# A change to a kernel

A Trainium2 kernel in Tile. Each change is traced through the code before it is run; then its result is given, and at the end why.

## The inputs

From the reference program:

~~~python
D_MODEL = 1024
BATCH = 1
SEQ = 512
DEPTH = 1
D_CONV = D_MODEL // 2
CONV_WIDTH = 31
M_INNER = D_MODEL // 2
M_HEADS = 4
M_HEAD_DIM = M_INNER // M_HEADS
QK_CONV_WIDTH = 4
CHUNK = 64
N_GROUPS = 4
E_PER_GROUP = 8
N_EXPERTS = N_GROUPS * E_PER_GROUP
TOP_K = 2
D_EXPERT = D_MODEL // 2
EXPERT_ROWS = 128
RMS_EPS = 1e-6
LN_EPS = 1e-5
IN_WIDTHS = (D_CONV, D_CONV, M_INNER, M_INNER, M_INNER, M_INNER, M_HEADS, M_HEADS, D_MODEL, D_MODEL)
D_IN = 2 * D_CONV + 4 * M_INNER + 2 * M_HEADS + 2 * D_MODEL
DEPTH_2 = 2
N_A_LAYERS = DEPTH_2 // 2
N_B_LAYERS = DEPTH_2 - N_A_LAYERS
A_HEADS = 8
A_DK = 128
A_DV = 128
A_CONV = 4
A_CHUNK = 64
A_QK = A_HEADS * A_DK
A_V = A_HEADS * A_DV
A_IN = 2 * A_QK + 2 * A_V + 2 * A_HEADS
B_HEADS = 16
B_KV_HEADS = 4
B_GROUP = B_HEADS // B_KV_HEADS
B_DH = 64
B_WINDOW = 128
B_BLOCK = 128
FFN_DIM = 2816
FFN_CONV = 3
EPS = 1e-6
_drawn_inputs = setup_inputs
def setup_inputs(seed=0):
    out = dict(first_inputs(seed))
    for name, value in second_inputs(seed + 1).items():
        if name != "x":
            out[name + "_2"] = value
    return out
def setup_inputs(seed=0):
    import zlib
    import numpy as np
    out = dict(_drawn_inputs(seed))
    spreads = {}
    factors = {'g_norm1': 6.671,
     'conv_dw_b': 5.256,
     'conv_ln_g': 8.0,
     'conv_ln_b': 6.669,
     'qk_conv_b': 7.338,
     'm_norm_g': 8.0,
     'g_norm2': 3.239,
     'b_rg': 8.0,
     'b_re': 8.0,
     'kv_norm_2': 3.631,
     'kv_b_2': 3.668,
     'b_norm_2': 6.147,
     'b_b_q_2': 8.0,
     'b_b_o_2': 9.834,
     'f_conv_b_2': 2.992,
     'b_sinks_2': 7.7}
    for name, (base, spread) in spreads.items():
        noise = np.random.default_rng([zlib.crc32(name.encode()), seed]).standard_normal(out[name].shape)
        drawn = base * np.exp(spread * noise) if base else spread * noise
        out[name] = __import__('jax').numpy.asarray(drawn.astype(out[name].dtype))
    for name, factor in factors.items():
        out[name] = (out[name] * factor).astype(out[name].dtype)
    return out
~~~

## The kernel

This version passes the check below. Parts that the changes do not touch are left out, as marked.

~~~python
from contextlib import ExitStack
import numpy as np
import concourse.bass as bass
import concourse.tile as tile
from concourse import mybir
from concourse.masks import make_identity
F32 = mybir.dt.float32
F32R = mybir.dt.float32r
I32 = mybir.dt.int32
U8 = mybir.dt.uint8
ACTF = mybir.ActivationFunctionType
ALU = mybir.AluOpType
AX = mybir.AxisListType
PSUM = bass.MemoryType.PSUM
DRAM = bass.MemoryType.DRAM
T = 512
NT = 4
D = 1024
KD = 8
EPS = 1e-6
WAITS = (24, 13)
class Net:
    def __init__(self, ctx, tc, a):
        self.ctx, self.tc, self.nc, self.a = ctx, tc, tc.nc, a
        self.pools = {}
        self.n = 0
        self.later = []
# ... lines 28 to 31 left out
        self.pools[name] = p
        return p
    def tl(self, pool, tag, shape, dt=F32, bufs=None):
        self.n += 1
        kw = {} if bufs is None else {"bufs": bufs}
        return self.pools[pool].tile(shape, dt, tag=tag, name=f"{tag}_{self.n}", **kw)
    def act(self, dt=F32, shape=(128, T)):
        return self.tl("act", "act", list(shape), dt)
    def small(self, shape, dt=F32, tag="small"):
        n = 1
        for x in shape[1:]:
            n *= x
        if n >= 24:
            return self.act(dt, shape)
        return self.tl("small", f"{tag}{shape[1:]}{dt}", list(shape), dt)
    def const(self, name, shape, dt=F32):
        return self.pools["cst"].tile(list(shape), dt, name=name, tag=name)
# ... lines 49 to 56 left out
        self.ident = self.const("ident", [128, 128])
# ... lines 58 to 65 left out
        nc.scalar.copy(out=self.pick, in_=z)
# ... lines 67 to 70 left out
    def wk_ps(self):
        return self.tl("ps", "wk", [128, T], F32, bufs=self.n_wk)
# ... lines 73 to 83 left out
        self.nc.scalar.copy(out=hi, in_=src)
        self.nc.vector.tensor_tensor(out=lo, in0=src, in1=hi.bitcast(F32), op=ALU.subtract)
    def split_act(self, src, scale=None):
# ... lines 87 to 95 left out
        for _ in self.dense_steps(p, w, x, first, last, off):
# ... lines 97 to 100 left out
        mm = self.nc.tensor.matmul
# ... lines 102 to 114 left out
        for _ in self.rsqrt_steps(y, x, n, scale, eps):
# ... lines 116 to 138 left out
    def colsums(self, p, src, first=True, last=True, c0=0):
        for i in range(NT):
            self.nc.tensor.matmul(out=p[:, c0 + i:c0 + i + 1], lhsT=src[:, i * 128:(i + 1) * 128], rhs=self.ones,
                                  start=first and i == 0, stop=last and i == NT - 1)
    def sumsq(self, p, hs, gain=None, c0=0, first=True, last=True, direct=False):
        nc = self.nc
        acc = None
        for k, h in enumerate(hs):
            sq = self.act()
# ... lines 148 to 150 left out
            elif k == 0:
                acc = sq
# ... lines 153 to 166 left out
        self.nc.scalar.copy(out=rb, in_=pb)
# ... lines 168 to 173 left out
    def rms_later(self, hs, gain, done, waits, eps=EPS):
# ... lines 175 to 177 left out
        acc, x = None, []
        for k, h in enumerate(hs):
            x.append(self.split_act(h, gain[:, k:k + 1]))
            sq = self.act()
            nc.scalar.activation(out=sq, in_=h, func=ACTF.Square)
            if acc is None:
                acc = sq
# ... lines 185 to 202 left out
        self.later = [(0, part(total, j, i)) for j in range(2) for i in range(NT)] + [(0, part(row, i)) for i in range(NT)]
        self.later[0] = waits[0], self.later[0][1]
        self.later[8] = waits[1], self.later[8][1]
        return x
    def tick(self):
        if self.later:
            n, f = self.later[0]
            if n:
                self.later[0] = n - 1, f
            else:
                self.later.pop(0)
                f()
# ... lines 215 to 225 left out
        mm = self.nc.tensor.matmul
        mm(out=p[:2 * n], lhsT=wc[:, k], rhs=x[0], start=k == 0, stop=False)
        mm(out=p[:n], lhsT=wc[:, k, :n], rhs=x[1], start=False, stop=k == KD - 1)
# ... lines 229 to 231 left out
        nc.scalar.copy(out=t[:2 * n], in_=p[:2 * n])
# ... lines 233 to 251 left out
    def ffn(self, hs, gain, w_up, taps, bias, w_down):
# ... lines 253 to 255 left out
        for half in range(2):
            av, ps = [], []
# ... lines 258 to 308 left out
class Delta:
# ... lines 310 to 332 left out
    def rows(self, name, p, n):
# ... lines 334 to 336 left out
        nc.scalar.copy(out=t[0:n], in_=p[0:n])
# ... lines 338 to 346 left out
    def delta(self, combine, first, gf, w_head, taps, dtB, alogB, onorm, w_out):
        nc = self.nc
        mm = nc.tensor.matmul
# ... lines 350 to 360 left out
        x2, x = combine(use, norms)
# ... lines 362 to 369 left out
        on = []
# ... lines 371 to 409 left out
    def dl_decays(self, p, r, dtB, alogB):
        nc = self.nc
        mm = nc.tensor.matmul
# ... lines 413 to 430 left out
        pg = self.wk_ps()
        g2 = g.rearrange("p n h -> p (n h)")
        mm(out=pg[:, 0:32], lhsT=self.tri, rhs=g2, start=True, stop=True)
        mm(out=pg[:, 32:64], lhsT=self.ones.to_broadcast([128, 128]), rhs=g2, start=True, stop=True)
# ... lines 435 to 438 left out
        pr = self.wk_ps()
# ... lines 440 to 448 left out
    def softplus(self, x, shape):
# ... lines 450 to 460 left out
        acc = n()
        nc.vector.tensor_scalar(out=acc, in0=z2, scalar1=1.0 / 17, scalar2=None, op0=ALU.mult)
        for c in (15, 13, 11, 9, 7, 5, 3):
            b = n()
            nc.vector.scalar_tensor_tensor(out=b, in0=acc, scalar=1.0 / c, in1=z2, op0=ALU.add, op1=ALU.mult)
            acc = b
# ... lines 467 to 517 left out
    def dl_pre(self, s, h):
        nc = self.nc
        mm = nc.tensor.matmul
# ... lines 521 to 561 left out
        qd, ke = self.act(), eg
# ... lines 563 to 587 left out
    def dl_blocks(self, s):
        nc = self.nc
        mm = nc.tensor.matmul
# ... lines 591 to 603 left out
        mm(out=pN[:, :w], lhsT=self.blk, rhs=M[:, :w], start=True, stop=True)
        nc.scalar.copy(out=M[:, w:], in_=pN[:, :w])
# ... lines 606 to 609 left out
        for j in range(B - 1):
            x2 = tiny("blk_t")
# ... lines 612 to 620 left out
        mm = nc.tensor.matmul
# ... lines 622 to 628 left out
        nc.scalar.copy(out=Tm, in_=pT)
# ... lines 630 to 659 left out
        mm = nc.tensor.matmul
# ... lines 661 to 663 left out
        S = None
# ... lines 665 to 705 left out
class Attn:
# ... lines 707 to 720 left out
    def attn(self, hs, g_kv, g_q, w_k, b_k, w_v, bvB, w_q, b_q, sinkB, w_o, b_o):
        nc = self.nc
        mm = nc.tensor.matmul
# ... lines 724 to 733 left out
        qs, oT, new, held, raws, outs = {}, [], [], {}, {}, [0]
        def weights(src, m):
            if m % 2 == 0:
                raws[0] = self.raw(src(m // 2), 2048)
            return self.split_w(raws[0][:, (m % 2) * 1024:(m % 2) * 1024 + 1024], 1024)
# ... lines 739 to 855 left out
    def attn_scores(self, s, qs, kk, nsink, sinkB):
# ... lines 857 to 866 left out
        ps = []
# ... lines 868 to 927 left out
    def attn_out(self, s, oT):
# ... lines 929 to 931 left out
        for j in range(2):
            self.nc.tensor.transpose(out=pq[:, j * 128:j * 128 + 128], in_=s["o"][:, j * 128:j * 128 + 128],
                                     identity=self.ident)
# ... lines 935 to 941 left out
class Mixer:
# ... lines 943 to 955 left out
    def ada_part(self, w_ada, parts, cs, b_ada, mod):
        for i in parts:
            acc = self.tl("ada", "acc", [128, 1024], F32, 1)
# ... lines 959 to 966 left out
    def ada_first(self, w_ada, cs, b_ada, mod, g_norm1, g1, xs, ts):
        nc = self.nc
        total = None
        for k, h in enumerate(xs):
            sq = self.act()
# ... lines 972 to 979 left out
        acc = self.tl("ada", "acc", [128, 1024], F32, 1)
# ... lines 981 to 987 left out
        for _ in norm:
# ... lines 989 to 1067 left out
    def ml_gates(self, w8, x, bifB):
        nc = self.nc
        mm = nc.tensor.matmul
# ... lines 1071 to 1084 left out
        mm(out=pb[:, :16], lhsT=self.tri, rhs=f2(sp), start=True, stop=False)
        mm(out=pb[:, :16], lhsT=self.ones.to_broadcast([128, 128]), rhs=f2(c), start=False, stop=True)
# ... lines 1087 to 1090 left out
        pr = self.wk_ps()
# ... lines 1092 to 1094 left out
        nc.scalar.copy(out=ur[0:4], in_=pr[0:4])
        nc.vector.tensor_tensor_scan(out=M, data0=ur[0:4], data1=ur[0:4], initial=0.0, op0=ALU.max, op1=ALU.max)
        pm = self.wk_ps()
        for n in range(NT):
            nc.tensor.transpose(out=pm[:, n * 4:n * 4 + 4], in_=M[:, n * 128:n * 128 + 128],
                                identity=self.ident[0:4, 0:4])
# ... lines 1101 to 1107 left out
    def ml_proj(self, s, h, w_kqv, x, taps, bias):
        nc = self.nc
        for j in range(2):
            n = 2 - j
            w = self.raw(w_kqv(h, j), n * 1024)
            for e in range(n):
# ... lines 1114 to 1124 left out
                else:
                    pv = self.wk_ps()
                    for i in range(NT):
                        nc.tensor.transpose(out=pv[:, i * 128:i * 128 + 128], in_=z[:, i * 128:i * 128 + 128],
                                            identity=self.ident)
# ... lines 1130 to 1136 left out
    def ml_head(self, s, h, g, out):
        nc = self.nc
        mm = nc.tensor.matmul
# ... lines 1140 to 1143 left out
        for n in range(NT):
            uc = self.ml_u[:, n, h:h + 1]
            wt = self.act()
# ... lines 1147 to 1152 left out
            if n < 3:
                nc.scalar.activation(out=wt[:, n * 128 + 128:], in_=pM[:, n * 128 + 128:], func=ACTF.Exp,
                                     scale=-1.0, bias=uc)
# ... lines 1156 to 1210 left out
    def mixer(self, c):
# ... lines 1212 to 1216 left out
        xs, ts, x = [], [], []
# ... lines 1218 to 1238 left out
        ys, ya, hm, so, sga, sgb = [], [], [None] * 4, [], [], []
# ... lines 1240 to 1273 left out
        for k in range(KD):
            t = self.act()
            nc.sync.dma_start(out=t, in_=c["xT"][k])
            xr.append(t)
        x1 = []
        for f in range(KD):
# ... lines 1280 to 1287 left out
            x1.append(t)
            self.moe_feed(f, t)
        return x1, mod
NE = 32
RB, RS = 128, 64
NBIG, NFIX = 4, 2
GROUPS = [[0, 1], [2, 3]] + [list(range(s, s + 4)) for s in range(NBIG, NE, 4)]
WHOLE = (4, 2)
STEPS = {("u", 1): [("rows", 0), ("rows_out", 1)], ("u", 2): [("turn", 0), ("silu", 1), ("parts", 2)],
         ("u", 5): [("rows", 0), ("rows_out", 1)], ("u", 7): [("copies", 1)], ("d", 3): [("y", 1)]}
# ... lines 1298 to 1301 left out
class Moe:
    def mconst(self, name, shape, dt=F32):
        return self.pools["mcst"].tile(list(shape), dt, name=name, tag=name)
    def moe_prep(self, ph):
# ... lines 1306 to 1308 left out
        for name, n, pattern, base, ch in (("rev", NE, [[-1, NE]], NE, 0), ("slot", RB, [[1, RB]], -int(BIG), 0),
                                           ("tokv", NT, [[-256, NT]], int(FAR), -2), ("bonus", NE, [[-1, NE]], NE - 1, 0),
                                           ("step", NE, [[1, NE]], 0, 0)):
            c[name] = self.mconst(name, [128, n])
            nc.gpsimd.iota(c[name], pattern=pattern, base=base, channel_multiplier=ch, allow_small_or_imprecise_dtypes=True)
        self.rev, self.slot, self.tokv, self.bonus, self.step = (c[n] for n in ("rev", "slot", "tokv", "bonus", "step"))
        for e in range(NFIX):
            nc.vector.tensor_scalar(out=self.bonus[:, e:e + 1], in0=self.bonus[:, e:e + 1], scalar1=float(FIRST * (NFIX - e)),
                                    scalar2=None, op0=ALU.add)
        self.cap = self.mconst("cap", [128, NE])
        for e in range(NFIX):
            nc.gpsimd.memset(self.cap[:, e:e + 1], float(FIRST * (NFIX - e) + 32 * RB + 31))
        nc.gpsimd.memset(self.cap[:, NFIX:NBIG], float(32 * RB + 31))
        nc.gpsimd.memset(self.cap[:, NBIG:], float(32 * RS + 31))
        i4 = self.ident.rearrange("p (n e) -> p n e", n=NT)
        self.mod32, self.agree, self.col = self.mconst("mod32", [128, NE]), self.mconst("agree", [128, 128]), self.mconst("col", [128, 1])
        self.fold = self.mconst("fold", [128, RS])
        a3 = self.agree.rearrange("p (n e) -> p n e", n=NT)
        t = self.small([128, NT])
        nc.vector.tensor_reduce(out=self.mod32, in_=self.ident.rearrange("p (n e) -> p e n", n=NT), axis=AX.X, op=ALU.add)
        nc.vector.tensor_reduce(out=t, in_=i4, axis=AX.X, op=ALU.add)
        nc.vector.scalar_tensor_tensor(out=a3, in0=self.step.unsqueeze(1).to_broadcast([128, NT, NE]), scalar=1.0,
                                       in1=t.unsqueeze(2).to_broadcast([128, NT, NE]), op0=ALU.add, op1=ALU.mult)
        nc.vector.tensor_scalar(out=self.agree, in0=self.agree, scalar1=-1.0, scalar2=None, op0=ALU.add)
        m = self.mconst("mod32_step", [128, NE])
        nc.vector.tensor_tensor(out=m, in0=self.mod32, in1=self.step, op=ALU.mult)
# ... lines 1335 to 1341 stand in the diff
        gg = self.const("gain2", [128, KD])
        nc.vector.scalar_tensor_tensor(out=gg, in0=mod[:, 32:40], scalar=1.0, in1=g2, op0=ALU.add, op1=ALU.mult)
        self.wg = self.act(shape=[128, KD, 36])
        nc.vector.tensor_tensor(out=self.wg, in0=w_r, in1=gg.unsqueeze(2).to_broadcast([128, KD, 36]), op=ALU.mult)
        p = self.wk_ps()
        for k in range(KD):
            nc.tensor.matmul(out=p[:, :36], lhsT=mod[:, 24 + k:25 + k].to_broadcast([128, 128]), rhs=w_r[:, k],
                             start=k == 0, stop=k == KD - 1)
        self.rc = self.const("rc", [128, 36])
        nc.vector.tensor_tensor(out=self.rc, in0=p[:, :36], in1=brB, op=ALU.add)
        self.gg2, self.sh2, self.xT = gg, mod[:, 24:32], []
        self.lg = self.wk_ps()
    def moe_feed(self, k, x):
        nc = self.nc
        sq, xg = self.act(), self.act()
        nc.scalar.activation(out=sq, in_=x, func=ACTF.Square)
        nc.scalar.activation(out=xg, in_=x, func=ACTF.Copy, scale=self.gg2[:, k:k + 1])
# ... lines 1359 to 1361 left out
        if k == 0:
            self.sq = sq
        elif k < KD - 1:
            nc.vector.tensor_tensor(out=self.sq, in0=self.sq, in1=sq, op=ALU.add)
        if k == KD - 2:
            self.colsums(self.lg, self.sq, False, False, 144)
        elif k == KD - 1:
            self.colsums(self.lg, sq, False, True, 144)
        if k % 4 == 0:
            self.xT.append([self.act() for _ in range(NT)])
        p = self.wk_ps()
        for i in range(NT):
            nc.tensor.transpose(out=p[:, i * 128:i * 128 + 128], in_=xg[:, i * 128:i * 128 + 128], identity=self.ident)
        for i in range(NT):
            nc.scalar.copy(out=self.xT[k // 4][i][:, (k % 4) * 128:(k % 4) * 128 + 128], in_=p[:, i * 128:i * 128 + 128])
    def moe_rows(self, r, hT):
        for xs in self.xT:
            hT.append([])
            for i, x in enumerate(xs):
                hT[-1].append(self.split_act(x, r[:, i:i + 1]))
                yield
    def first_max(self, x, n, rev, m, o):
        nc = self.nc
        bc = lambda t: t.unsqueeze(2).to_broadcast([128, NT, n])
        rv = rev.unsqueeze(1).to_broadcast([128, NT, n])
        r = self.small([128, NT])
        e, s = (self.small([128, NT, n]) for _ in range(2))
# ... lines 1389 to 1398 left out
    def router(self, r, out):
        nc = self.nc
        mm = nc.tensor.matmul
# ... lines 1402 to 1408 left out
        gm, m0, m1 = (self.small([128, NT], tag="m") for _ in range(3))
        og = self.small([128, NT, 4])
        E1, E2, oh0, oh1 = (self.small([128, NT, NE]) for _ in range(4))
# ... lines 1412 to 1417 left out
        nc.vector.tensor_tensor(out=g8(E1), in0=g8(E),
                                in1=off.rearrange("p (n g) -> p n g", g=4).unsqueeze(3).to_broadcast([128, NT, 4, 8]),
# ... lines 1420 to 1431 left out
        mm(out=pp[:, :128], lhsT=self.stri, rhs=f2(OH), start=True, stop=False)
# ... lines 1433 to 1435 left out
        one = self.ones.to_broadcast([128, 128])
        mm(out=pp[:, :128], lhsT=one, rhs=f2(C)[:, :128], start=False, stop=True)
        mm(out=pp[:, 128:128 + NE], lhsT=one, rhs=C[:, NT], start=True, stop=True)
        q, kr = self.act(shape=[128, NT, NE]), self.act(shape=[128, NE])
        nc.vector.scalar_tensor_tensor(out=f2(q), in0=f2(OH), scalar=-BIG, in1=pp[:, :128], op0=ALU.mult, op1=ALU.add)
        nc.vector.scalar_tensor_tensor(out=kr, in0=pp[:, 128:128 + NE], scalar=32.0, in1=self.bonus, op0=ALU.mult, op1=ALU.add)
        ps = self.act()
        nc.scalar.copy(out=ps[:, :128], in_=pp[:, :128])
        out.update(G=G, gm=gm, m0=m0, m1=m1, oh=(oh0, oh1), pp=ps, q=q, kr=kr)
        self.q0 = q
        yield
    def gu_ps(self):
        return self.tl("ps", "gu", [128, T], F32, bufs=4)
    def by_place(self, t):
        p, u = self.gu_ps(), self.act(shape=[128, 128])
        self.nc.tensor.transpose(out=p[:, :128], in_=t, identity=self.ident)
        self.nc.scalar.copy(out=u, in_=p[:, :128])
        self.nc.tensor.matmul(out=p[:, 128:256], lhsT=u, rhs=self.perm, start=True, stop=True)
        return p[:, 128:256]
    def moe_order(self, q, kr, **_):
# ... lines 1456 to 1461 left out
        self.perm = self.mconst("perm", [128, 128])
        nc.vector.tensor_scalar(out=self.perm, in0=self.agree, scalar1=rk, scalar2=None, op0=ALU.is_equal)
        p = self.gu_ps()
        nc.tensor.matmul(out=p[:, :NE], lhsT=self.col[0:NE].to_broadcast([NE, 128]), rhs=self.perm[0:NE, 0:NE],
                         start=True, stop=True)
        nc.tensor.matmul(out=p[:, NE:2 * NE], lhsT=kc[0:NE].to_broadcast([NE, 128]), rhs=self.perm[0:NE, 0:NE],
                         start=True, stop=True)
        self.order = self.mconst("order", [128, NE], I32)
# ... lines 1470 to 1476 stand in the diff
        nc = self.nc
        mm = nc.tensor.matmul
        d, eg = self.small([128, NT, 4]), self.small([128, NT, 4])
        se, pg, dm, ex, s1, rs = (self.small([128, NT], tag="wt") for _ in range(6))
        nc.vector.tensor_tensor(out=d, in0=G, in1=gm.unsqueeze(2).to_broadcast([128, NT, 4]), op=ALU.subtract)
        nc.scalar.activation(out=eg, in_=d, func=ACTF.Exp)
        nc.vector.tensor_reduce(out=se, in_=eg, axis=AX.X, op=ALU.add)
        nc.vector.reciprocal(out=pg, in_=se)
        wt = self.const("wtok", [128, NT, 2])
        nc.vector.tensor_tensor(out=dm, in0=m1, in1=m0, op=ALU.subtract)
        nc.scalar.activation(out=ex, in_=dm, func=ACTF.Exp)
        nc.vector.tensor_scalar(out=s1, in0=ex, scalar1=1.0, scalar2=None, op0=ALU.add)
        nc.vector.reciprocal(out=rs, in_=s1)
# ... lines 1490 to 1516 stand in the diff
        cc, cnt = self.act()[:, :w], self.act()[:, :w]
        nc.gpsimd.iota(cc, pattern=[[NE, w]], base=NE * NE, channel_multiplier=0, allow_small_or_imprecise_dtypes=True)
        b3 = lambda t: t.rearrange("p (b e) -> p b e", b=nb)
        nc.vector.tensor_tensor(out=b3(cc), in0=b3(cc), in1=self.okeys[:, :NE].unsqueeze(1).to_broadcast([128, nb, NE]),
                                op=ALU.add)
        for b in range(nb):
            nc.vector.scalar_tensor_tensor(out=b3(cnt)[:, b], in0=self.cap, scalar=float(32 * RB * b),
                                           in1=self.okeys[:, NE:], op0=ALU.add, op1=ALU.is_lt)
        no, top, ti = self.small([128, 1]), self.small([128, 16]), self.small([128, 16], I32)
# ... lines 1526 to 1530 left out
        over = self.mconst("over", [128, 2, 17], I32)
# ... lines 1532 to 1536 left out
        sh, bk, fw = self.small([128, 16]), self.small([128, 16], I32), self.small([128, 16])
        nc.vector.tensor_scalar(out=bk, in0=ti, scalar1=10, scalar2=None, op0=ALU.logical_shift_right)
        nc.vector.tensor_scalar(out=sh, in0=bk, scalar1=float(RB), scalar2=None, op0=ALU.mult)
        nc.vector.tensor_scalar(out=fw, in0=over[:, 1, :16], scalar1=float(NBIG), scalar2=float(RS - RB), op0=ALU.is_ge,
                                op1=ALU.mult)
        nc.vector.tensor_tensor(out=sh, in0=sh, in1=fw, op=ALU.add)
        nc.scalar.dma_start(out=self.od, in_=sh)
        self.over = over
    def places(self, s, q, r):
        self.nc.vector.tensor_tensor(out=s, in0=self.slot[:, :r].unsqueeze(1).to_broadcast([128, NT, r]),
                                     in1=q.unsqueeze(2).to_broadcast([128, NT, r]), op=ALU.is_equal)
    def ex_rows(self, hT, qs, xs, r):
# ... lines 1549 to 1553 left out
        for k in range(KD):
            p = self.tl("ps", "xg", [128, T], F32, bufs=2)
# ... lines 1556 to 1567 left out
            for i in range(n):
                xs[i].append(x[:, i * 2 * r:(i + 1) * 2 * r])
            yield s
    def ex_products(self, outs, l, w, first, last):
        if len(w) == 1:
            ps = ((l.bitcast(F32), w[0]),)
        else:
            wh, wl = w
            ps = ((l, wh), (l, wl)) if l.shape[-1] == 2 * RS else ((l[:, :RB], wh), (l[:, :RB], wl), (l[:, RB:], wh))
        for p, (x, y) in enumerate(ps):
            for i, o in enumerate(outs):
                self.nc.tensor.matmul(out=o, lhsT=x, rhs=y[:, i * T:(i + 1) * T], start=first and p == 0,
                                      stop=last and p == len(ps) - 1)
    def ex_split(self, src, whole):
        return (src,) if whole else self.split_w(src, 1024)
    def ex_up(self, xs, w_gu, side=lambda q: None, before=lambda q: None):
        pg, pu = self.gu_ps(), self.gu_ps()
        for q in range(4):
            w = self.raw(w_gu(q), 2048)
            before(q)
            for j in range(2):
                k = 2 * q + j
                wp = self.ex_split(w[:, j * 1024:(j + 1) * 1024], k == WHOLE[0] and xs[k].shape[-1] == 2 * RS)
# ... lines 1591 to 1606 stand in the diff
        for _ in self.turn_steps(a, u, t):
            pass
        return t
    def turn_steps(self, a, u, out):
        nc = self.nc
        p = self.tl("ps", "xg", [128, T], F32, bufs=2)
        if u is None:
            for k in range(4):
                nc.tensor.transpose(out=p[:, k * RB:(k + 1) * RB], in_=a[:, k * 128:k * 128 + 128], identity=self.ident)
# ... lines 1616 to 1618 left out
            out += [(ah[:, k * RB:(k + 1) * RB], al[:, k * RB:(k + 1) * RB]) for k in range(4)]
            return
        for j, t in enumerate((a, u)):
            for k in range(4):
                nc.tensor.matmul(out=p[:, j * 256 + k * RS:j * 256 + (k + 1) * RS], lhsT=t[:, k * 128:k * 128 + 128],
                                 rhs=self.fold, start=True, stop=True)
        yield
        s, h = self.act(), self.act(F32R)
        g, m = s[:, :256], s[:, 256:]
        nc.scalar.activation(out=g, in_=p[:, :256], func=ACTF.Silu)
        nc.vector.tensor_tensor(out=m, in0=g, in1=p[:, 256:], op=ALU.mult)
        yield
# ... lines 1631 to 1637 stand in the diff
        outs = [ys[:, i * T:(i + 1) * T] for i in range(2)]
        for q in range(2):
            w = self.raw(w_dn(q), 2048)
            for j in range(2):
                k = 2 * q + j
                wp = self.ex_split(w[:, j * 1024:(j + 1) * 1024], k == WHOLE[1] and r == RS)
                if r == RS:
# ... lines 1645 to 1652 stand in the diff
        n = D // len(ys)
# ... lines 1654 to 1660 stand in the diff
        nc.gpsimd.indirect_dma_start(out=self.yd, out_offset=bass.IndirectOffsetOnAxis(ap=rows[:r], axis=0), in_=y[:r],
                                     in_offset=None, bounds_check=2 * T - 1, oob_is_err=False)
    def three(self, outs, l, w, first, last):
        (lh, ll), (wh, wl) = l, w
        for p, (x, y) in enumerate(((lh, wh), (lh, wl), (ll, wh))):
            for i, o in enumerate(outs):
                self.nc.tensor.matmul(out=o, lhsT=x, rhs=y[:, i * T:(i + 1) * T], start=first and p == 0,
                                      stop=last and p == 2)
    def moe_experts(self, hT, w_gu, w_dn, order, rest):
        nc = self.nc
        xn = [[] for _ in GROUPS[0]]
        first = self.ex_rows(hT, [self.q0[:, :, e] for e in GROUPS[0]], xn, RB)
        next(first)
        order()
        ids, rows = {}, None
# ... lines 1676 to 1683 left out
        def weights(w, e, m):
            i = expert(e)
            return w[i, m] if e < NFIX else w[bass.ds(i, 1), m].rearrange("a p c -> (a p) c")
        def side(q):
            nonlocal t, due
            if e and rows:
                due += 16 / sides
                while due > 0.5:
                    next(rows, None)
                    due -= 1
            if q == 1 and a is not None:
                t = self.ex_turn(*a)
        def before(q):
            if e == 0:
                for _ in range(4):
# ... lines 1699 to 1701 left out
        for i, g in enumerate(GROUPS[:last + 1]):
            x, xn = xn, [[] for _ in GROUPS[i + 1]]
            rows = self.ex_rows(hT, [self.qv[:, s, 0:4] for s in GROUPS[i + 1]], xn, 256 // len(GROUPS[i + 1]))
            sides, due = 4 * (len(g) - (i == 0)), 0
            for e in g:
                b = self.ex_up(x[e - g[0]], lambda m: weights(w_gu, e, m), side, before)
# ... lines 1708 to 1714 stand in the diff
        E = mybir.EngineType
        with self.tc.manual_schedule(engines={E.PE, E.DVE, E.Activation, E.SP}):
            self.moe_steady(hT, lambda e, m: weights(w_gu, e, m), lambda e, q: weights(w_dn, e, q), xn, a)
    def moe_steady(self, hT, w_gu, w_dn, x, up):
        nc = self.nc
        seq = []
        for e in range(NBIG, NE + 1):
            seq += [(e, "u", k) for k in range(KD) if e < NE] + [(e - 1, "d", k) for k in range(4)]
        whole = lambda e, t, k: e >= NBIG and k == WHOLE[t == "d"]
        splits = [s for s in seq if not whole(*s)]
        raws, parts, late = {}, {}, []
        groups = [g for g in GROUPS if g[0] >= NBIG]
        xs, ps, ups, turns, hs, outs = {}, {}, {NBIG - 1: up}, {}, {}, {}
        for e, rows in zip(groups[0], x):
            xs[e] = rows
        rows = None
        def half(e, t, k):
            if k % 2 == 0:
                raws[e, t] = self.raw((w_gu if t == "u" else w_dn)(e, k // 2), 2048)
            return raws[e, t][:, (k % 2) * 1024:(k % 2) * 1024 + 1024]
        todo = list(seq)
        def split():
            while whole(*todo[0]):
                s = todo.pop(0)
                parts[s] = (half(*s),)
            s = todo.pop(0)
            parts[s] = self.split_w(half(*s), 1024)
            for p in late:
                p[0] -= 1
            while late and late[0][0] <= 0:
                late.pop(0)[1]()
            return s
        def step(name, e):
# ... lines 1748 to 1754 stand in the diff
                next(turns[e - 1])
            elif name == "silu":
                next(turns[e - 1], None)
# ... lines 1758 to 1764 stand in the diff
                for i, g in enumerate(groups):
                    if g[0] == e:
                        for _ in rows or ():
                            pass
                        rows = iter(())
                        if i + 1 < len(groups):
                            q = groups[i + 1]
                            new = [[] for _ in q]
                            rows = self.ex_rows(hT, [self.qv[:, s, 0:4] for s in q], new, RS)
                            xs.update(zip(q, new))
            want = min(n + AHEAD, len(seq) - 1)
            while cut < want:
                if todo:
                    if all(whole(*s) for s in todo):
                        s = todo.pop(0)
# ... lines 1780 to 1785 left out
            w = parts.pop((e, t, k))
            if t == "u":
                if k == 0:
                    ps[e] = self.gu_ps(), self.gu_ps()
                self.ex_products(ps[e], xs[e][k], w, k == 0, k == KD - 1)
            else:
                if k == 0:
                    if e == NE - 1:
                        o = outs[e] = [self.gu_ps() for _ in range(2)]
                    else:
                        y = self.tl("ps", "py", [128, D], F32, bufs=1)
                        outs[e], o = [y], [y[:, i * T:(i + 1) * T] for i in range(2)]
                if e >= NBIG:
# ... lines 1799 to 1801 left out
            for name, d in STEPS.get((t, k), ()):
                if d:
                    late.append([d, lambda name=name, e=e: step(name, e)])
# ... lines 1805 to 1811 left out
    def moe_more(self, hT, w_gu, w_dn):
        nc, tc = self.nc, self.tc
        n = nc.values_load(self.over[0:1, 0, 16:17], min_val=0, max_val=16)
        qd = self.qd.rearrange("p (e c) -> p e c", e=NE)
        raws, w = [self.tl("raw", "raw", [128, 2048]) for _ in range(2)], self.w_pair()
        with tc.For_i(0, n) as i:
# ... lines 1818 to 1824 stand in the diff
            x = [[]]
            for s in self.ex_rows(hT, [q], x, RB):
# ... lines 1827 to 1844 stand in the diff
        for j in range(2):
            for i in range(NT):
                for k in range(2):
# ... lines 1848 to 1870 stand in the diff
                c = (k % 4) * 128
                nc.tensor.transpose(out=p[:, i * 128:i * 128 + 128], in_=ys[k // 4, i, 1][:, c:c + 128], identity=self.ident)
            t = self.res()
            nc.vector.scalar_tensor_tensor(out=t, in0=p, scalar=mod[:, 40 + k:41 + k], in1=x1[k], op0=ALU.mult,
# ... lines 1875 to 1884 stand in the diff
            for k in ks:
                use(k, x[k])
        first(0)
        first(1)
        with self.tc.manual_schedule(engines={mybir.EngineType.PE}):
            for k in range(4):
                second(k)
            for k in range(4):
                third(k)
                square(k)
            uses(0)
            for k in range(4, KD):
# ... lines 1897 to 1915 stand in the diff
        nc.vector.tensor_scalar(out=t, in0=v[:, 0], scalar1=EPS, scalar2=None, op0=ALU.mult)
        nc.vector.scalar_tensor_tensor(out=v[:, 1], in0=sv[:, 1], scalar=1.0 / D, in1=t, op0=ALU.mult, op1=ALU.add)
        rr = self.rsqrt_cols(v.rearrange("p c n -> p (c n)"), 8, 1.0, 0.0)
        return rr[:, 0:4], rr[:, 4:8]
VEC = [("c", 8), ("b_ada", 48), ("g_norm1", 8), ("g_norm2", 8), ("g_final", 8), ("dw_b", 4), ("ln_g", 4), ("ln_b", 4),
# ... lines 1921 to 1930 left out
class Kernel(Net, Delta, Attn, Mixer, Moe):
    def run(self):
        nc, a = self.nc, self.a
        self.setup()
        nv, nr = sum(n for _, n in VEC), sum(n for _, n in ROW)
        vec = self.const("vec", [128, nv])
        nc.sync.dma_start(out=vec[:, :64], in_=a["vec"][:, :64])
        row = self.const("row", [128, nr])
        def load_consts():
            nc.sync.dma_start(out=vec[:, 64:], in_=a["vec"][:, 64:])
            nc.sync.dma_start(out=row, in_=a["row"].to_broadcast([128, nr]))
# ... lines 1942 to 1949 left out
        two = lambda n: lambda i: a[n][i]
# ... lines 1951 to 1954 left out
        with ExitStack() as ph:
# ... lines 1956 to 1958 left out
            with ExitStack() as q:
                self.pool("ada", 3, ctx=q)
                self.pool("ps", 1, PSUM, ctx=q)
# ... lines 1962 to 1967 left out
            with ExitStack() as q:
                self.pool("ps", 1, PSUM, ctx=q)
                self.moe_experts(hT, a["w_gu"], a["w_dn"], lambda: self.moe_order(**rt), lambda: self.router_rest(**rt))
                first = self.delta_first(a["a_g"], two("a_h"))
                self.moe_more(hT, a["w_gu"], a["w_dn"])
# ... lines 1973 to 1998 left out
def host_layout(i):
# ... lines 2000 to 2006 left out
    rows = lambda w: w.reshape(8, 128, -1).transpose(1, 0, 2).reshape(128, -1)
# ... lines 2008 to 2010 left out
    at = tiles(aw[:, :4096])
# ... lines 2012 to 2028 left out
    out = dict(
# ... lines 2030 to 2037 left out
        w_dn=i["w_e_down"][0].reshape(32, 2, 2, 128, 1024).transpose(0, 1, 3, 2, 4).reshape(32, 2, 128, 2048),
# ... lines 2039 to 2055 left out
~~~

## The check

Each version is built for the chip and then run in the instruction-level simulator with its race detector on. The run must end, and the outputs must be finite and agree with the reference within bounds. A version can fail by a data race, a semaphore race, a deadlock, NaN or inf, wrong values, a read of memory that it has not written, or a refusal by the build. The simulator fills memory that was never written with NaN and refuses most reads of bytes that still belong to an earlier tile. Tile gives a tile its slot at its first write; tiles of one tag take their slots in the order in which the code first writes them, while other ready work may be reordered; a deadlock over slots is found when the kernel is built.

## Change 1, to the kernel above

~~~diff
--- before.py
+++ after.py
@@ -1335,7 +1335,7 @@
         nc.vector.tensor_reduce(out=self.col, in_=m, axis=AX.X, op=ALU.add)
         nc.vector.tensor_tensor(out=self.fold, in0=self.ident[:, :RS], in1=self.ident[:, RS:], op=ALU.add)
         self.yd = self.pools["dram"].tile([2 * T, D], F32, name="yd")
-        self.qd = self.pools["dram"].tile([128, NE * 8], F32, name="qd")
+        self.qd = self.pools["dram"].tile([128, NE * 12], F32, name="qd")
         self.od = self.pools["dram"].tile([128, 16], F32, name="od")
     def moe_pre(self, mod, g2, w_r, brB):
         nc = self.nc
@@ -1470,7 +1470,7 @@
         nc.vector.tensor_copy(out=self.order, in_=p[:, :NE])
         self.okeys = self.act(shape=[128, 2 * NE])
         nc.vector.tensor_copy(out=self.okeys, in_=p[:, :2 * NE])
-        self.qv = self.act(shape=[128, NE, 8])
+        self.qv = self.act(shape=[128, NE, 12])
         nc.vector.tensor_copy(out=self.qv[:, :, 0:4].rearrange("p e n -> p n e"),
                               in_=self.by_place(q.rearrange("p n e -> p (n e)")).rearrange("p (n e) -> p n e", n=NT))
     def router_rest(self, G, gm, m0, m1, oh, pp, q, kr):
@@ -1490,27 +1490,38 @@
         nc.vector.tensor_tensor(out=wt[:, :, 0], in0=rs, in1=pg, op=ALU.mult)
         nc.vector.tensor_tensor(out=wt[:, :, 1], in0=wt[:, :, 0], in1=ex, op=ALU.mult)
         self.wt = wt
-        V = []
+        V = [self.act(shape=[128, NT, 2 * NE]) for _ in range(2)]
         pp3 = pp[:, :128].rearrange("p (n e) -> p n e", n=NT)
         pr = self.gu_ps()
         for j in range(2):
-            t, qj, v, s = self.small([128, NT, NE]), self.small([128, NT]), self.small([128, NT, NE]), self.act()
+            t, qj, v, s = self.small([128, NT, NE]), self.small([128, NT]), V[j], self.act()
             nc.vector.scalar_tensor_tensor(out=t, in0=pp3, scalar=-BIG, in1=oh[j], op0=ALU.add, op1=ALU.mult)
             nc.vector.tensor_reduce(out=qj, in_=t, axis=AX.X, op=ALU.add)
-            nc.vector.scalar_tensor_tensor(out=v, in0=self.tokv.unsqueeze(2).to_broadcast([128, NT, NE]), scalar=-float(j),
-                                           in1=oh[j], op0=ALU.add, op1=ALU.mult)
+            nc.vector.scalar_tensor_tensor(out=v[:, :, :NE], in0=self.tokv.unsqueeze(2).to_broadcast([128, NT, NE]),
+                                           scalar=-float(j), in1=oh[j], op0=ALU.add, op1=ALU.mult)
+            nc.vector.tensor_tensor(out=v[:, :, NE:], in0=wt[:, :, j:j + 1].to_broadcast([128, NT, NE]), in1=oh[j],
+                                    op=ALU.mult)
             self.places(s.rearrange("p (n c) -> p n c", n=NT), qj, RB)
             for n in range(NT):
-                mm(out=pr[:NE, :RB], lhsT=v[:, n], rhs=s[:, n * RB:(n + 1) * RB], start=j + n == 0, stop=j + n == 4)
-            V.append(v)
-        vs, lt = self.small([128, NT, NE]), self.act(shape=[128, RB])
-        nc.scalar.copy(out=lt[:NE], in_=pr[:NE, :RB])
-        mm(out=pr[:, RB:RB + NE], lhsT=lt[:NE], rhs=self.perm[0:NE, 0:NE], start=True, stop=True)
+                mm(out=pr[:2 * NE, :RB], lhsT=v[:, n], rhs=s[:, n * RB:(n + 1) * RB], start=j + n == 0, stop=j + n == 4)
+        vs, lt = self.act(shape=[128, NT, 2 * NE]), self.act(shape=[128, 2 * RB])
+        nc.scalar.copy(out=lt[:2 * NE, :RB], in_=pr[:2 * NE, :RB])
+        nc.scalar.copy(out=lt[NE:2 * NE, RB:].rearrange("p (e c) -> p e c", e=2),
+                       in_=pr[NE:2 * NE, :RS].unsqueeze(1).to_broadcast([NE, 2, RS]))
+        mm(out=pr[:, RB:RB + NE], lhsT=lt[:NE, :RB], rhs=self.perm[0:NE, 0:NE], start=True, stop=True)
+        for i in range(2):
+            mm(out=pr[:, RB + (i + 1) * NE:RB + (i + 2) * NE], lhsT=lt[NE:2 * NE, i * RB:(i + 1) * RB],
+               rhs=self.perm[NE:2 * NE, NE:2 * NE], start=True, stop=True)
+        self.wrow = self.mconst("wrow", [128, 2, NE])
+        nc.scalar.copy(out=self.wrow.rearrange("p i e -> p (i e)"), in_=pr[:, RB + NE:RB + 3 * NE])
         self.lst = self.mconst("lst", [128, NE], I32)
         nc.vector.tensor_scalar(out=self.lst, in0=pr[:, RB:RB + NE], scalar1=-1.0, scalar2=FAR, op0=ALU.mult, op1=ALU.add)
         nc.vector.tensor_tensor(out=vs, in0=V[0], in1=V[1], op=ALU.add)
-        nc.vector.tensor_copy(out=self.qv[:, :, 4:8].rearrange("p e n -> p n e"),
-                              in_=self.by_place(vs.rearrange("p n e -> p (n e)")).rearrange("p (n e) -> p n e", n=NT))
+        for i in range(2):
+            u = self.act(shape=[128, NT, NE])
+            nc.vector.tensor_copy(out=u, in_=vs[:, :, i * NE:(i + 1) * NE])
+            nc.vector.tensor_copy(out=self.qv[:, :, 4 + 4 * i:8 + 4 * i].rearrange("p e n -> p n e"),
+                                  in_=self.by_place(u.rearrange("p n e -> p (n e)")).rearrange("p (n e) -> p n e", n=NT))
         nc.scalar.dma_start(out=self.qd, in_=self.qv.rearrange("p e c -> p (e c)"))
         nb = -(-(T - RS) // RB)
         w = nb * NE
@@ -1591,16 +1602,16 @@
                 self.ex_products((pg, pu), xs[k], wp, k == 0, k == KD - 1)
                 if j:
                     side(q)
-        return self.ex_act(pg, pu, xs[0].shape[-1] // 2)
-    def ex_act(self, pg, pu, r):
+        return self.ex_act(pg, pu)
+    def ex_act(self, pg, pu, weight=None):
         nc = self.nc
         s, a = self.act(), self.act()
-        if r == RB:
+        if weight is None:
             nc.scalar.activation(out=s, in_=pg, func=ACTF.Silu)
             nc.vector.tensor_tensor(out=a, in0=s, in1=pu, op=ALU.mult)
             return a, None
         nc.scalar.copy(out=s, in_=pg)
-        nc.scalar.copy(out=a, in_=pu)
+        nc.scalar.activation(out=a, in_=pu, func=ACTF.Copy, scale=weight)
         return s, a
     def ex_turn(self, a, u):
         t = []
@@ -1631,7 +1642,7 @@
         h4 = h.rearrange("p (k e c) -> p k e c", k=4, e=2)
         self.split(h4[:, :, 0], h4[:, :, 1], m.rearrange("p (k c) -> p k c", k=4))
         out += [h[:, k * 128:(k + 1) * 128] for k in range(4)]
-    def ex_down(self, a, w_dn, rows):
+    def ex_down(self, a, w_dn, rows, weight):
         nc = self.nc
         r = RS if not isinstance(a[0], tuple) else RB
         ys = self.tl("ps", "py", [128, D], F32, bufs=1)
@@ -1645,8 +1656,8 @@
                     self.ex_products(outs, a[k], wp, k == 0, k == 3)
                 else:
                     self.three(outs, a[k], wp, k == 0, k == 3)
-        self.ex_out([ys], rows, r)
-    def ex_out(self, ys, rows, r):
+        self.ex_out([ys], rows, r, weight)
+    def ex_out(self, ys, rows, r, weight):
         nc = self.nc
         y = self.tl("y", "y", [128, D])
         t = None if r == RB else self.tl("y", "y", [128, D])
@@ -1654,7 +1665,7 @@
         for i, p in enumerate(ys):
             c = slice(i * n, i * n + n)
             if r == RB:
-                nc.scalar.copy(out=y[:, c], in_=p)
+                nc.scalar.activation(out=y[:, c], in_=p, func=ACTF.Copy, scale=weight)
             else:
                 nc.scalar.copy(out=t[:RS, c], in_=p[RS:])
                 nc.vector.tensor_tensor(out=y[:RS, c], in0=p[:RS], in1=t[:RS, c], op=ALU.add)
@@ -1708,7 +1719,7 @@
                 if e == 1:
                     rest()
                 if e:
-                    self.ex_down(t, lambda q: weights(w_dn, e - 1, q), self.lst[:, e - 1:e])
+                    self.ex_down(t, lambda q: weights(w_dn, e - 1, q), self.lst[:, e - 1:e], self.wrow[:, 0, e - 1:e])
                 a = b
             for _ in rows:
                 pass
@@ -1748,7 +1759,7 @@
             if name == "rows" or name == "rows_out":
                 next(rows, None)
             elif name == "copies":
-                ups[e] = self.ex_act(*ps.pop(e), RS)
+                ups[e] = self.ex_act(*ps.pop(e), self.wrow[:, 1, e:e + 1])
             elif name == "turn":
                 hs[e - 1] = []
                 turns[e - 1] = self.turn_steps(*ups.pop(e - 1), hs[e - 1])
@@ -1758,7 +1769,7 @@
             elif name == "parts":
                 next(turns[e - 1], None)
             elif name == "y":
-                self.ex_out(outs.pop(e), self.lst[:, e:e + 1], RS if e >= NBIG else RB)
+                self.ex_out(outs.pop(e), self.lst[:, e:e + 1], RS if e >= NBIG else RB, self.wrow[:, 0, e:e + 1])
         cut = -1
         for n, (e, t, k) in enumerate(seq):
             if t == "u" and k == 0:
@@ -1818,7 +1829,7 @@
             self.fixed = raws * 3, w
             e = nc.values_load(self.over[0:1, 0, bass.ds(i, 1)], min_val=0, max_val=31)
             c = nc.values_load(self.over[0:1, 1, bass.ds(i, 1)], min_val=0, max_val=31)
-            qv, sh, q, l = self.small([128, 8]), self.small([128, 1]), self.small([128, 4]), self.small([128, 1], I32)
+            qv, sh, q, l = self.small([128, 12]), self.small([128, 1]), self.small([128, 4]), self.small([128, 1], I32)
             nc.sync.dma_start(out=qv, in_=qd[:, bass.ds(c, 1), :].rearrange("p a c -> p (a c)"))
             nc.sync.dma_start(out=sh, in_=self.od[:, bass.ds(i, 1)])
             nc.vector.tensor_scalar(out=q, in0=qv[:, 0:4], scalar1=sh, scalar2=None, op0=ALU.subtract)
@@ -1827,18 +1838,20 @@
                 pass
             p = self.gu_ps()
             for t in range(NT):
-                nc.tensor.matmul(out=p[:, 0:1], lhsT=s[:, t, :RB].bitcast(F32), rhs=qv[:, 4 + t:5 + t],
-                                 start=t == 0, stop=t == NT - 1)
+                for i in range(2):
+                    nc.tensor.matmul(out=p[:, i:i + 1], lhsT=s[:, t, :RB].bitcast(F32), rhs=qv[:, 4 + 4 * i + t:5 + 4 * i + t],
+                                     start=t + i == 0, stop=t + i == NT)
+            w1 = self.small([128, 1])
+            nc.vector.tensor_copy(out=w1, in_=p[:, 1:2])
             nc.vector.tensor_scalar(out=l, in0=p[:, 0:1], scalar1=-1.0, scalar2=FAR, op0=ALU.mult, op1=ALU.add)
             a = self.ex_up(x[0], lambda m: w_gu[bass.ds(e, 1), m].rearrange("a p c -> (a p) c"))
-            self.ex_down(self.ex_turn(*a), lambda q: w_dn[bass.ds(e, 1), q].rearrange("a p c -> (a p) c"), l)
+            self.ex_down(self.ex_turn(*a), lambda q: w_dn[bass.ds(e, 1), q].rearrange("a p c -> (a p) c"), l, w1)
         self.fixed = None
     def moe_combine(self, x1, mod, gf, gain, use, norms):
         nc = self.nc
-        gg, g2 = self.const("gain3", [128, KD]), self.const("ones_gf2", [128, KD, 2])
+        gg, g2 = self.const("gain3", [128, KD]), self.const("gf2", [128, KD])
         nc.vector.tensor_tensor(out=gg, in0=gf, in1=gain, op=ALU.mult)
-        nc.vector.memset(g2[:, :, 0], 1.0)
-        nc.vector.tensor_tensor(out=g2[:, :, 1], in0=gf, in1=gf, op=ALU.mult)
+        nc.vector.tensor_tensor(out=g2, in0=gf, in1=gf, op=ALU.mult)
         x2, x = [], []
         yv = self.yd.rearrange("(n p k) (j d) -> j n k p d", p=128, k=2, j=2)
         ys = {}
@@ -1848,23 +1861,16 @@
                     y = self.act()
                     nc.sync.dma_start(out=y, in_=yv[j, i, k])
                     ys[j, i, k] = y
-        rows = self.wk_ps()
+        acc = [self.act(), self.act()]
         def columns():
-            t, p = self.act(), self.wk_ps()
-            nc.scalar.copy(out=t[0:2], in_=rows[0:2])
-            for i in range(NT):
-                nc.tensor.transpose(out=p[:, 2 * i:2 * i + 2], in_=t[0:2, i * 128:i * 128 + 128], identity=self.ident[0:2, 0:2])
+            p = self.wk_ps()
+            for j in range(2):
+                self.colsums(p, acc[j], j == 0, j == 1, j * NT)
             return p
         def first(j):
             for i in range(NT):
                 a, b = ys[j, i, 0], ys[j, i, 1]
-                nc.scalar.activation(out=a, in_=a, func=ACTF.Copy, scale=self.wt[:, i, 0:1])
-                if j and i % 2:
-                    nc.scalar.activation(out=b, in_=b, func=ACTF.Copy, scale=self.wt[:, i, 1:2])
-                    nc.gpsimd.tensor_tensor(out=b, in0=b, in1=a, op=ALU.add)
-                else:
-                    nc.vector.scalar_tensor_tensor(out=b, in0=b, scalar=self.wt[:, i, 1:2], in1=a, op0=ALU.mult,
-                                                   op1=ALU.add)
+                (nc.gpsimd if j and i % 2 else nc.vector).tensor_tensor(out=b, in0=b, in1=a, op=ALU.add)
         def second(k):
             p = self.wk_ps()
             for i in range(NT):
@@ -1875,10 +1881,14 @@
                                            op1=ALU.add)
             x2.append(t)
         def square(k):
+            if k == 0:
+                nc.scalar.activation(out=acc[0], in_=x2[k], func=ACTF.Square)
+                nc.vector.tensor_scalar(out=acc[1], in0=acc[0], scalar1=g2[:, k:k + 1], scalar2=None, op0=ALU.mult)
+                return
             sq = self.act()
             nc.scalar.activation(out=sq, in_=x2[k], func=ACTF.Square)
-            self.later.append((1, lambda: nc.tensor.matmul(out=rows[0:2], lhsT=g2[:, k], rhs=sq, start=k == 0,
-                                                           stop=k == KD - 1)))
+            nc.vector.scalar_tensor_tensor(out=acc[1], in0=sq, scalar=g2[:, k:k + 1], in1=acc[1], op0=ALU.mult, op1=ALU.add)
+            (nc.gpsimd if k < 5 else nc.vector).tensor_tensor(out=acc[0], in0=acc[0], in1=sq, op=ALU.add)
         def third(k):
             x.append(self.split_act(x2[k], gg[:, k:k + 1]))
         def uses(*ks):
@@ -1897,19 +1907,17 @@
                 second(k)
             for k in range(4, KD):
                 square(k)
-            uses(1, 2)
-            while self.later:
-                self.tick()
+            uses(1, 2, 3)
             row = norms(columns())
             for k in range(4, KD):
                 third(k)
-            uses(3, 4, 5)
+            uses(4, 5)
             row()
             uses(6, 7)
         return x2, x
     def two_norms(self, sums):
         nc = self.nc
-        sv = sums[:, :8].rearrange("p (n c) -> p c n", c=2)
+        sv = sums[:, :8].rearrange("p (c n) -> p c n", c=2)
         v = self.small([128, 2, NT])
         t = self.small([128, NT])
         nc.vector.tensor_scalar(out=v[:, 0], in0=sv[:, 0], scalar1=1.0 / D, scalar2=EPS, op0=ALU.mult, op1=ALU.add)
~~~

### Trace

1. The hunks in order.
- `qd` widens to `NE * 12` columns; `qv` to [128, 32, 12].
- `router_rest`: `V[j]` becomes [128, 4, 64], token values in `:NE`, weights in `NE:`. The group in `pr` writes 64 partitions. `lt` is [128, 256]. Two new matmuls, new `wrow` [128, 2, 32], `qv[:, :, 4:12]` filled through `by_place` twice.
- `ex_act` takes `weight`; `ex_up` passes none.
- `ex_down` and `ex_out` take `weight`; the RB copy becomes a scaled activation.
- Callers pass `wrow[:, 0, ...]` or `wrow[:, 1, ...]`.
- `moe_more`: `qv` [128, 12], two interleaved groups in `p[:, 0:2]`, new `w1`.
- `moe_combine`: `g2` [128, 8], `acc` pair replaces PSUM `rows`, `first` only adds, `uses` regrouped.
- `two_norms` reads `(c n)`.

2. The group in `pr`. `start=j + n == 0` fires only at j=0, n=0, on 64 partitions, so it clears both quadrants. `stop=j + n == 4` fires only at j=1, n=3, the last. `lhsT=v[:, n]` is [128, 64] and contiguous; both halves of `v` are written just before, and `wt` is written above the loop. Rows 0:32 hold token values per expert and slot, rows 32:64 the weights. An empty slot sums to 0 in both. Sound.

3. The copies into `lt`. `lt[:64, :128]` comes from `pr[:64, :128]`. `lt[32:64, 128:256]` gets `pr[32:64, :64]` twice through a broadcast read. `lt[:32, 128:]` and partitions 64 up stay unwritten. Readers: `lt[:NE, :RB]`, `lt[32:64, 0:128]`, `lt[32:64, 128:256]`. All three lie inside written ranges.

4. The three matmuls after the copies. The first reads partitions 0:32 and writes `pr[:, 128:160]`. The new ones read `lt[NE:2 * NE, ...]` and `self.perm[NE:2 * NE, NE:2 * NE]`, both from partition 32, and write `pr[:, 160:192]` and `pr[:, 192:224]`. The Trainium skill, "TensorE: Matmul & The Clock Gate", says the row tile follows the operands' start partition and that matmuls in distinct row groups run concurrently. So the first is row tile (0,0), the second row tile (32,0). Both write all 128 partitions of `pr`, a `gu` tile of [128, 512] fp32, 2 KiB, one bank.

5. Are these two writes kept apart? The Trainium skill, "PSUM — Partial Sum Buffer", says different row tiles may not access one bank at the same time, that software must synchronise them, and that two such TensorE writes into one bank and quadrant raise the collision error at four or more fp32 columns; here each writes 32. Tile gives two TensorE instructions on one tile queue order only, which does not cover writes from different row tiles.

6. Could a wait of the second matmul order it after the first? Its inputs: `lt[32:64, :128]` from the first ScalarE copy, which the first matmul also needs, and `perm`, written in `moe_order`. Its write-after-read on the bank is against the two ScalarE copies out of `pr`, and the first matmul carries the same. Nothing it waits on depends on the first matmul's completion. The reader of `pr[:, 128:160]`, the `lst` line, is traced after all three matmuls, so it cannot sit between them as a dependency. The pair follows directly in the code with no wait between them: a bank conflict between row tile 0 and row tile 32. The old code had one matmul here, after the copy. In `moe_order` the two matmuls on one bank both read partitions 0:32, one row tile, so that case does not clear this one.

7. Values, were the pair ordered. `agree[p, (n, e)]` is `e` where n equals p's quadrant, else -1; `perm` is `agree == rk`. If `rk` repeats modulo 32, block [32:64, 32:64] equals block [0:32, 0:32]. The lines computing `rk` are left out. `by_place` uses all of `perm` blockwise, which fits that layout. Each later `start=True` clears bits only, and no accumulation follows. `wrow` is copied from columns 160:224, both written.

8. Where weights apply. RB experts: `ex_up` returns `(a, None)`; before, r was `xs[0].shape[-1] // 2`, and groups of 2 give `256 // 2 = 128 = RB`. In the loop before the steady part, x for e=0..3 has RB rows; the `xn` made for `GROUPS[2]` with 64 rows goes to `moe_steady`, given `last`, whose line is left out. The weight enters at `ex_out`. RS experts: `wrow[:, 1, e]` holds the 64 slot weights twice, matching the hi and lo row halves that `fold` adds; scaling `pu` is linear through `m = g * u`. The RS branch of `ex_out` ignores `weight`, so nothing is scaled twice. `rest()` runs at e == 1 before the first `ex_down`, so `wrow` exists and is written first. Consistent.

9. `moe_more`. The order is (t,i) = (0,0),(0,1),(1,0)…(3,1). `start` only at (0,0); (0,1) finds its bit clear in column 1 and overwrites, later ones add. `stop=t + i == NT` holds only at (3,1). Disjoint columns with one start is the idiom that the PSUM page lists as working. Columns read: 4..7 and 8..11 of 12. `w1` and `sh` share tag `small[1]` and dtype; `sh` is finished before `w1` is written, and the pool depth is left out.

10. `moe_combine`. `acc[0]` and `acc[1]` are first written in `square(0)`, before any read. `scalar_tensor_tensor` on `acc[1]` and the add on `acc[0]` run for k=1..7; GpSimd operands are SBUF only. `columns` calls `colsums` with j=0: first, c0=0; j=1: last, c0=4. One start, eight disjoint columns, each overwritten on a clear bit. The layout is `(c n)`, matching `two_norms`. `uses(1, 2, 3)` needs `x[3]`, made in the first loop; `uses(4, 5)` follows `third(4..7)`. The removed `later` entries and tick loop go together. `first` adds rows already weighted.

11. Slots. `acc` holds two more `act` slots and `router_rest` two or three more; the depth of `act` is left out, so no total can be formed. One `wk` tile, `rows`, is freed. `wrow` adds 256 bytes per partition.

12. Weighing. The values trace through, and every new read has a writer. The one fault that the printed lines show is in steps 4 to 6: back-to-back matmuls from row tiles 0 and 32 into the single bank of `pr`, with no wait between them. It is met in `router_rest`, on every run. A slot deadlock at build would come earlier but rests on unseen pool depths. The forecast is a PSUM bank conflict reported as a data race.

Verdict before the run: it fails with a data race (chance of passing: 35 in 100).

### Result

The version failed with a data race.

~~~text
PsumBankConflict: PSUM bank conflict (core 0): PE WRITE(gu_899_4091) and the earlier PE WRITE(gu_899_4091) both use PSUM bank 4, partitions 0-31, and nothing orders them: the earlier instruction is PE instruction #1891 and engine PE is only synchronized with PE instructions through #1887. PSUM collision: two Tensor Engine matmuls from different row tiles (stationary operands at SBUF partitions 0 and 32, tiling mode 32x128) write the same PSUM bank quadrant (partitions 0-127 and 0-127) without ordering. The PE array runs different row tiles of one tiling mode concurrently; on trn2 this is NRT error 1004 (PSUM_COLLISION) at 4 or more fp32 columns per matmul and silently wrong sums at 1-2 columns.
Prior Instruction I-4120 :  PE Matmult wait:S[Activation_49]>=341 out=[dt.float32@gu_899_4091_set+128:[[512, 128], [1, 32]]] in=[dt.float32@perm_3671_set:[[128, 32], [1, 32]], dt.float32@act_907_4117_set:[[256, 32], [1, 128]]] start_tensor_calc=True stop_tensor_calc=True tile_size=(32, 128) tile_position=(0, 0) 
Current Instruction I-4121 :  PE Matmult out=[dt.float32@gu_899_4091_set+160:[[512, 128], [1, 32]]] in=[dt.float32@perm_3671_set+4128:[[128, 32], [1, 32]], dt.float32@act_907_4117_set+8192:[[256, 32], [1, 128]]] start_tensor_calc=True stop_tensor_calc=True tile_size=(32, 128) tile_position=(32, 0) 
~~~

## Trying a fix

Steps 4 to 6 of the trace found this fault: I-4120 at tile_position (0, 0) and I-4121 at (32, 0) write gu_899_4091 at +128 and +160, in bank 4. The repair brings the weight rows to partitions 0-31, so one row tile serves all three products.

~~~diff
--- before.py
+++ after.py
@@ -1505,12 +1505,13 @@
             for n in range(NT):
                 mm(out=pr[:2 * NE, :RB], lhsT=v[:, n], rhs=s[:, n * RB:(n + 1) * RB], start=j + n == 0, stop=j + n == 4)
-        vs, lt = self.act(shape=[128, NT, 2 * NE]), self.act(shape=[128, 2 * RB])
-        nc.scalar.copy(out=lt[:2 * NE, :RB], in_=pr[:2 * NE, :RB])
-        nc.scalar.copy(out=lt[NE:2 * NE, RB:].rearrange("p (e c) -> p e c", e=2),
+        vs, lt = self.act(shape=[128, NT, 2 * NE]), self.act(shape=[128, 3 * RB])
+        nc.scalar.copy(out=lt[:NE, :RB], in_=pr[:NE, :RB])
+        nc.scalar.copy(out=lt[:NE, RB:2 * RB], in_=pr[NE:2 * NE, :RB])
+        nc.scalar.copy(out=lt[:NE, 2 * RB:].rearrange("p (e c) -> p e c", e=2),
                        in_=pr[NE:2 * NE, :RS].unsqueeze(1).to_broadcast([NE, 2, RS]))
         mm(out=pr[:, RB:RB + NE], lhsT=lt[:NE, :RB], rhs=self.perm[0:NE, 0:NE], start=True, stop=True)
         for i in range(2):
-            mm(out=pr[:, RB + (i + 1) * NE:RB + (i + 2) * NE], lhsT=lt[NE:2 * NE, i * RB:(i + 1) * RB],
-               rhs=self.perm[NE:2 * NE, NE:2 * NE], start=True, stop=True)
+            mm(out=pr[:, RB + (i + 1) * NE:RB + (i + 2) * NE], lhsT=lt[:NE, (i + 1) * RB:(i + 2) * RB],
+               rhs=self.perm[0:NE, 0:NE], start=True, stop=True)
         self.wrow = self.mconst("wrow", [128, 2, NE])
         nc.scalar.copy(out=self.wrow.rearrange("p i e -> p (i e)"), in_=pr[:, RB + NE:RB + 3 * NE])
~~~

All three products now read partitions 0-31 of `lt` and `perm`, so they share row tile 0 and queue order suffices. Columns 0:384 of `lt[:NE]` are all written before being read, and no PSUM or `act` tile is added. The copies from partitions 32-63 to 0-31 shift partitions, as the passing `t[:RS]` copy from `p[RS:]` does. What remains is a fault in later code, chiefly `moe_more` or `moe_combine`, that the stop hid; the trace found none. Chance of passing: 86 in 100.

The patched version passed the check.

The run confirms that with all three products in row tile 0 the collision is gone and the outputs stay within bounds, though the patched version was not run on a chip. The patch cures the fault: all three matmuls are now in one row tile, and it is different row tiles of one tiling mode that run concurrently. It adds a third ScalarE copy and widens `lt` from 256 to 384 columns. No other printed place needs mending.

## Why change 1 failed

The rule that decides the case comes from the Trainium skill, "PSUM — Partial Sum Buffer": different row tiles may not write one bank at the same time unless software synchronises them, even on disjoint columns. Before the change `pr` received one product after the copy, so no second row tile followed it. By that page a chip would raise error 1004 at this width (not run on a chip).

The trace in hindsight. Steps 4 to 6 decided it. Step 2 recounts as true: the sums j + n run 0, 1, 2, 3, 1, 2, 3, 4, so `start` fires only on the first matmul and `stop` only on the last. Steps 7, 8, 9 and 11 rested in part on left-out lines (`rk`, `last`, pool depths). The patched version keeps the group, the weights and the combine as changed, so its pass clears those of slots and values in the simulator. It no longer reads `perm[NE:2 * NE, NE:2 * NE]` by itself, so the doubt of step 7 about that block falls away for the weight products.

To carry over. When a change adds a matmul whose operands start at another 32-partition group and whose output shares a PSUM tile with a neighbouring matmul, compare the two row tiles. Different row tiles of one tiling mode that write one bank and quadrant need separate PSUM tiles, or a wait or an explicit drain between them, even on disjoint columns; or the operands can be brought to one partition group, so that a single row tile does the work.
